# A change to a kernel

A Trainium2 kernel in raw Bass for eight cores. Each change is traced through the code before it is run; then its result is given, and at the end why.

## The inputs

From the reference program:

~~~python
D_MODEL = 1024
BATCH = 8
SEQ = 2048
DEPTH = 4
D_MIX = D_MODEL
EPS = 1e-6
GLA_HEADS = 4
GLA_DV_TOTAL = D_MIX // 2
GLA_DK_TOTAL = GLA_DV_TOTAL // 2
GLA_DK = GLA_DK_TOTAL // GLA_HEADS
GLA_DV = GLA_DV_TOTAL // GLA_HEADS
GLA_LOW_RANK = 16
GLA_GATE_NORM = 16.0
GLA_CHUNK = 64
S5_WIDTH = D_MIX // 4
S5_GROUP = 16
S5_GROUPS = S5_WIDTH // S5_GROUP
S5_STATE = 64
S5_DT_MIN = 1e-3
S5_DT_MAX = 1e-1
RG_WIDTH = D_MIX // 4
RG_HEADS = 4
RG_HEAD_DIM = RG_WIDTH // RG_HEADS
RG_CONV = 4
RG_C = 8.0
D_FF = 2816
FFN_CONV = 3
IN_SIZES = (GLA_DK_TOTAL, GLA_DK_TOTAL, GLA_DV_TOTAL, GLA_DV_TOTAL, GLA_LOW_RANK, S5_WIDTH, RG_WIDTH, RG_WIDTH)
D_IN = 2 * GLA_DK_TOTAL + 2 * GLA_DV_TOTAL + GLA_LOW_RANK + S5_WIDTH + 2 * RG_WIDTH
def setup_inputs(seed: int = 0) -> dict:
    key = jax.random.key(seed)
    ks = jax.random.split(key, 32)
    f32 = jnp.float32
    L = DEPTH
    G, P = S5_GROUPS, S5_STATE
    def nrm(k, shape, scale):
        return scale * jax.random.normal(k, shape, f32)
    def gain(k, shape):
        return 1.0 + 0.02 * jax.random.normal(k, shape, f32)
    a0 = jax.random.uniform(ks[23], (L, RG_WIDTH), f32, 0.9, 0.999)
    return {
        "x": jax.random.normal(ks[0], (BATCH, SEQ, D_MODEL), f32),
        "attn_norm": gain(ks[1], (L, D_MODEL)),
        "w_in": nrm(ks[2], (L, D_MODEL, D_IN), D_MODEL ** -0.5),
        "gla_w_gk_up": nrm(ks[3], (L, GLA_LOW_RANK, GLA_DK_TOTAL), GLA_LOW_RANK ** -0.5),
        "gla_b_gk": nrm(ks[4], (L, GLA_DK_TOTAL), 0.1),
        "gla_norm": gain(ks[5], (L, GLA_DV)),
        "s5_lambda_re": -0.5 + nrm(ks[6], (L, G, P), 0.01),
        "s5_lambda_im": jnp.pi * jnp.arange(P, dtype=f32) + nrm(ks[7], (L, G, P), 0.01),
        "s5_log_dt": jax.random.uniform(ks[8], (L, G), f32, math.log(S5_DT_MIN), math.log(S5_DT_MAX)),
        "s5_b_re": nrm(ks[9], (L, G, P, S5_GROUP), (2 * S5_GROUP) ** -0.5),
        "s5_b_im": nrm(ks[10], (L, G, P, S5_GROUP), (2 * S5_GROUP) ** -0.5),
        "s5_c_re": nrm(ks[11], (L, G, S5_GROUP, P), (2 * P) ** -0.5),
        "s5_c_im": nrm(ks[12], (L, G, S5_GROUP, P), (2 * P) ** -0.5),
        "s5_d": nrm(ks[13], (L, S5_WIDTH), 1.0),
        "s5_w_glu": nrm(ks[14], (L, S5_WIDTH, S5_WIDTH), S5_WIDTH ** -0.5),
        "s5_b_glu": nrm(ks[15], (L, S5_WIDTH), 0.01),
        "s5_norm": gain(ks[16], (L, S5_WIDTH)),
        "rg_conv_w": nrm(ks[17], (L, RG_CONV, RG_WIDTH), RG_CONV ** -0.5),
        "rg_conv_b": nrm(ks[18], (L, RG_WIDTH), 0.01),
        "rg_w_a": nrm(ks[19], (L, RG_HEADS, RG_HEAD_DIM, RG_HEAD_DIM), RG_HEAD_DIM ** -0.5),
        "rg_b_a": nrm(ks[20], (L, RG_WIDTH), 0.01),
        "rg_w_x": nrm(ks[21], (L, RG_HEADS, RG_HEAD_DIM, RG_HEAD_DIM), RG_HEAD_DIM ** -0.5),
        "rg_b_x": nrm(ks[22], (L, RG_WIDTH), 0.01),
        "rg_lambda": jnp.log(a0) - jnp.log1p(-a0),
        "rg_norm": gain(ks[24], (L, RG_WIDTH)),
        "w_out": nrm(ks[25], (L, D_MIX, D_MODEL), D_MIX ** -0.5),
        "mlp_norm": gain(ks[26], (L, D_MODEL)),
        "w_up": nrm(ks[27], (L, D_MODEL, 2 * D_FF), D_MODEL ** -0.5),
        "mlp_conv_w": nrm(ks[28], (L, FFN_CONV, D_FF), FFN_CONV ** -0.5),
        "mlp_conv_b": nrm(ks[29], (L, D_FF), 0.01),
        "w_down": nrm(ks[30], (L, D_FF, D_MODEL), D_FF ** -0.5),
        "final_norm": gain(ks[31], (D_MODEL,)),
    }
~~~

## The kernel

This version passes the check below. Parts that the changes do not touch are left out, as marked.

~~~python
import contextlib
import math
import numpy as np
import concourse.bass as bass
import concourse.mybir as mybir
from concourse.bass_utils import run_bass_kernel_spmd
F32 = mybir.dt.float32
BF16 = mybir.dt.bfloat16
I32 = mybir.dt.int32
ALU = mybir.AluOpType
AF = mybir.ActivationFunctionType
DEPTH = 4
NT = 2048
TB = 512
NBB = 4
# ... lines 16 to 28 left out
class Steps:
    def __init__(self, handle, names):
        self.h = handle
        self.place = {n: i for i, n in enumerate(names)}
        assert len(self.place) == len(names)
        self.per = len(names)
        self.n = 0
    def at(self, blk, name):
        return blk * self.per + self.place[name] + 1
    def end(self, blk):
        return (blk + 1) * self.per
    def did(self, ins, blk, name):
        assert self.n + 1 == self.at(blk, name), (self.n, blk, name)
        ins.then_inc(self.h, 1)
        self.n += 1
# ... lines 44 to 51 left out
        self.depth, self.wide = depth, wide
# ... lines 53 to 59 left out
def build_program(nlayers=DEPTH):
# ... lines 61 to 73 left out
    win_d = dram("w_in", [DEPTH, 14, 128, 8, 128])
# ... lines 75 to 79 left out
    low = lambda name, shape: nc.dram_tensor(name, shape, BF16).ap()
    win_b = low("win_b", [DEPTH, 14, 128, 8, 128])
# ... lines 82 to 92 left out
    def alloc(name, shape, dt, at=None):
# ... lines 94 to 100 left out
    def A_(name, shape, dt):
        return alloc(name, shape, dt)[0]
    xb = [A_("xb%d" % i, [128, 8, TB], F32) for i in range(3)]
    AM = A_("AM", [128, 8, TB], BF16)
    AF_ = A_("AF", [128, 8, TB], BF16)
    interm = A_("interm", [128, NJ, TB], BF16)
# ... lines 107 to 111 left out
    wct = [A_("wct%d" % i, [128, 8, 128], BF16) for i in range(4)]
    qkg0 = cur[0]
    qT = A_("qT", [128, 2, TB], BF16)
    kT = A_("kT", [128, 2, TB], BF16)
    gT = A_("gT", [128, 4, TB], BF16)
# ... lines 117 to 120 left out
    uT = A_("uT", [128, 2, TB], BF16)
    PT, _ = alloc("PT", [128, 2, TB], BF16, at=ut0)
    rx = A_("rx", [128, 2, 3 + TB], F32)
    rg0 = (cur[0] + 31) // 32 * 32
    rgT = A_("rgT", [128, 2, TB], BF16)
# ... lines 126 to 130 left out
    W2, _ = alloc("W2", [128, 8, 64], F32, at=w20)
    U = A_("U", [128, 2, 2, 128], F32)
    xc0 = cur[0]
    XC = A_("XC", [128, 2, TB], F32)
    T1 = A_("T1", [128, TB], F32)
    T2 = A_("T2", [128, TB], F32)
    Aa = A_("Aa", [128, TB], F32)
    xcb = A_("xcb", [128, TB], BF16)
    gkl = xcb
    l0 = cur[0]
    Lb = A_("Lb", [128, 2, TB], F32)
    Tc = A_("Tc", [128, 8, 64], F32)
    Ts = A_("Ts", [128, 8, 64], F32)
    s50 = cur[0]
    Gr = A_("Gr", [128, 8, 64], F32)
    Gi = A_("Gi", [128, 8, 64], F32)
    W1 = A_("W1", [128, 8, 64], F32)
    s5_end = cur[0]
    y2b, _ = alloc("y2b", [128, 2, TB], BF16, at=w20)
    YT = [Gr[:].rearrange("p a c -> p (a c)"), Gi[:].rearrange("p a c -> p (a c)")]
    W1f = W1[:].rearrange("p a c -> p (a c)")
    Rn = A_("Rn", [128, TB], F32)
    E5 = A_("E5", [128, 8, 9, 2, 32], BF16)
# ... lines 154 to 159 stand in the diff
    rgc = [A_("rgc%d" % i, [128, 16], F32) for i in range(2)]
    cst = A_("cst", [128, NCC], F32)
    identb = A_("identb", [128, 128], BF16)
    onesb = A_("onesb", [128, 128], BF16)
    segb = A_("segb", [128, TB], BF16)
# ... lines 165 to 173 left out
    gm = small[:, 0:16].rearrange("p (q n) -> p q n", n=8)
    gd = small[:, 16:34].rearrange("p (q n) -> p q n", n=9)
# ... lines 176 to 181 left out
    S = {}
# ... lines 183 to 185 left out
        S[name], o = alloc("su_" + name, shape, dt, at=o)
        assert o <= s5_end
    for n in ['dt', 'ar', 'th', 'nr', 'den', 'kr', 'ki', 'w8a', 'w8b']:
# ... lines 189 to 197 left out
    t2f = Lb[:].rearrange("p k t -> p (k t)")
    t2w = XC[:, 1, :].rearrange("p (a c) -> p a c", c=64)
    t1w = XC[:, 0, :].rearrange("p (a c) -> p a c", c=64)
    ps = nc.alloc_psum_tensor("ps", [128, 8, 512], F32)
    cmask = cst[:, CC_MASK:CC_MASK + 128]
    st = contextlib.ExitStack()
# ... lines 204 to 213 stand in the diff
    ip_pe = Steps(sem("ip_pe"), INT)
# ... lines 215 to 223 stand in the diff
                                   'o0', 'o1', 'o2', 'o3', 'o4', 'o5', ('y', 0), ('y', 1), ('gl', 0), ('gl', 1), ('n', 0), ('n', 1)])
    s5_act = Steps(sem("s5_act"), [('gelu', 0), ('gelu', 1), ('th', 0), ('th', 1), ('sq', 0), ('sq', 1), 'ln', 'ex'])
    s5_pe = Steps(sem("s5_pe"), [*[('h', a) for a in range(4)], ('y', 0), ('y', 1), ('glu', 0), ('glu', 1), 'n'])
    s5_pool = Steps(sem("s5_pool"), ['p0', 'p1', 'p2', 'p3', 'cr', 'ci', 's0', ('c', 0), ('c', 1)])
# ... lines 228 to 234 stand in the diff
                  [('sc', 2 * p), ('sc', 2 * p + 1), ('kv', p), ('O', 2 * p), ('O', 2 * p + 1), ('ss', 2 * p), ('ss', 2 * p + 1)]]])
    op_pe = Steps(sem("op_pe"), list(K8))
    op_dve = Steps(sem("op_dve"), list(K8))
    ff_pe = Steps(sem("ff_pe"), [(s, j) for j in range(NJ) for s in 'ug'] + [('d', i) for i in K8])
    ff_act = Steps(sem("ff_act"), [x for j in range(NJ) for x in ([('gelu', j - 1)] if j else []) + [('i', j)]] + [('gelu', NJ - 1)])
    ff_dve = Steps(sem("ff_dve"), [x for j in range(NJ) for x in ([('tt', j - 1)] if j else []) + [('s1', j), ('cy', j), ('ed', j), ('s2', j)]] + [('tt', NJ - 1)])
    ff_pool = Steps(sem("ff_pool"), ['e0', 'e1', 'e2', 'e3'])
    fd_dve = Steps(sem("fd_dve"), list(K8))
    cst_dve = Steps(sem("cst_dve"), ['ones', 'eps0', 'eps1', 'eps2', 'hpi', 'ln8', 'lnh', 'kt', 'e5', 's0'])
    su_dve = Steps(sem("su_dve"), ['g0', 'g1', 'g2', 'g3', 'k1', 'k2', 'nb', 'ha', 'hx', 'hg', 'tA', 'clip9', 'w8', 'ang', 'clipT',
                                   'abs9', 'absT', 'B', 'E5r', 'E5', 'Wr', 'W'])
    su_chain = Steps(sem("su_chain"), [0])
    su_act = Steps(sem("su_act"), ['e', 'l', 'dt', 'eA', 'mag', 'sn9', 'snT', 'cs9', 'csT', *[('KT', a) for a in range(4)],
                                   *[('WH', n) for n in K8]])
    su_pe = Steps(sem("su_pe"), ['KT', *[('WH', n) for n in K8]])
    su_pool = Steps(sem("su_pool"), ['Wx0'])
    cst_l, idb_l, sgb_l, pz_l, lw_l, st_l = [Loads(sem(n)) for n in ("cst_l", "idb_l", "sgb_l", "pz_l", "lw_l", "st_l")]
    low_l = [[Loads(sem("low_l%d_%d" % (l, g))) for g in range(3)] for l in range(DEPTH)]
    pl_l = [Loads(sem("pl_l%d" % i)) for i in range(2)]
    x_l = [Loads(sem("x_l%d" % i)) for i in range(3)]
    ring = lambda name, depth, wide: Ring([sem("%s_%d" % (name, i)) for i in range(2 * depth)], depth, wide)
# ... lines 256 to 259 left out
    bk_wct, bk_up, bk_wv = [[Loads(sem("%s_%d" % (n, i))) for i in range(d)] for n, d in (("bk_wct", 4), ("bk_up", 3), ("bk_wv", 1))]
# ... lines 261 to 269 left out
    WCT = 23
    nwct = lambda m, i: WCT * m + i
    IN_W = {n: i for i, n in enumerate([n for n in INT if n[0] != 'v'])}
# ... lines 273 to 285 left out
    part = lambda q: slice(2 * q, 2 * q + 2)
    def load(e, sig, out, in_):
        e.dma_start(out=out, in_=in_).then_inc(sig.h, 16)
    def kept(bk, n):
# ... lines 290 to 302 stand in the diff
            pm, pi = (w - 4) // WCT, (w - 4) % WCT
            if pi < 15:
                e.wait_ge(ip_pe.h, ip_pe.at(pm, [n for n in INT if n[0] != 'v'][pi]))
            else:
# ... lines 307 to 315 left out
    def load_wv(e, m):
        if m >= 2:
            e.wait_ge(ff_pe.h, ff_pe.end(m - 2))
        elif m == 1:
            e.wait_ge(ip_pe.h, ip_pe.at(0, 'v3'))
# ... lines 321 to 338 left out
    def load_dn(e, s, i):
        if s == 0 and i < 2:
            e.wait_ge(*kept(bk_wv, 0))
        if i >= 2:
            e.wait_ge(ff_pe.h, ff_pe.at(s, ('d', i - 2)))
        elif s + 1 < NBLK:
            e.wait_ge(ip_pe.h, ip_pe.at(s + 1, 'v3'))
        else:
            e.wait_ge(ff_pe.h, ff_pe.end(s - 1))
        load(e, dn_l.sig(8 * s + i), wdn[i % 2][:], (wdn_b if s else wdn_d)[s // NBB][i])
# ... lines 349 to 369 left out
    def tensor_program(e):
        def mm(out, lhsT, rhs, start, stop, **kw):
            return e.matmul(out, lhsT=lhsT, rhs=rhs, start=start, stop=stop, **kw)
        def norm_sum(q, src):
            if q == 0:
                e.wait_ge(cst_dve.h, cst_dve.end(0))
            if q > 0:
                e.wait_ge(nm_act.h, nm_act.at(q - 1, 'ln'))
# ... lines 378 to 413 left out
        def rg_gates(m, k):
# ... lines 415 to 419 left out
            e.wait_ge(rg_act.h, rg_act.at(m, ('xcb', k)))
            for gi in range(2):
                for hl in range(2):
                    ins = mm(ps[QS(hl), 6 + gi, :], rgw[QS(hl), gi, k, :], xcb[QS(hl), :], True, True)
                rg_pe.did(ins, m, (('gr', 'gi')[gi], k))
        def s5_h(m):
            e.wait_ge(ip_act.h, ip_act.at(m, 'x0'))
            e.wait_ge(ip_dve.h, ip_dve.at(m, 'x1'))
# ... lines 428 to 437 left out
        def s5_y(m):
            e.wait_ge(s5_dve.h, s5_dve.at(m, 'o5'))
            e.wait_ge(rg_act.h, rg_act.at(m, ('ti', 0)))
            if m > 0:
                e.wait_ge(s5_pool.h, s5_pool.at(m - 1, 's0'))
            for k in range(2):
                for tau in range(8):
                    mm(ps[:, 6 + k, tau * 64:512], KT[:, k, tau, :], uT[:, k, 0:(8 - tau) * 64], tau == 0, False, skip_group_check=True)
                for t in K8:
                    for ri in range(2):
                        for a in range(4):
                            ins = mm(ps[32 * a:32 * a + 32, 6 + k, t * 64:(t + 1) * 64], E5[:, 4 * k + a, t + 1, ri, :],
                                     S5S[:, 2 * a + k, ri, 0:64], False, t == 7 and ri == 1 and a == 3,
# ... lines 451 to 471 stand in the diff
            s5_pe.did(ins, m, 'n')
            for kk in range(2):
                e.wait_ge(rg_act.h, rg_act.at(m, ('sq', kk)))
                ins = mm(ps[:, 5, :], onesb[:], AM[:, 6 + kk, :], kk == 0, kk == 1)
            rg_pe.did(ins, m, 'n')
# ... lines 477 to 483 stand in the diff
        def ga_scores(m, p):
            for hl in range(2):
                h = 2 * p + hl
                if p == 0:
                    e.wait_ge(s5_act.h, s5_act.at(m, 'ln'))
                    e.wait_ge(rg_act.h, rg_act.at(m, 'nln'))
                else:
                    e.wait_ge(ga_dve.h, ga_dve.at(m, ('stt', hl)))
                for b in range(4):
                    tb = slice(b * 128, (b + 1) * 128)
                    ins = mm(ps[:, 4 + hl, tb], kT[QS(hl), p, tb], qT[QS(hl), p, tb], True, True)
                ga_pe.did(ins, m, ('sc', h))
        def ga_kv(m, p):
            if p == 0:
                e.wait_ge(ga_act.h, ga_act.at(m, 'kt0'))
                e.wait_ge(ga_dve.h, ga_dve.at(m, 'kt1'))
            else:
                e.wait_ge(ga_act.h, ga_act.at(m, ('ln', 1)))
# ... lines 502 to 507 left out
            ga_pe.did(ins, m, ('kv', p))
        def ga_out(m, p):
            for hl in range(2):
                h = 2 * p + hl
                e.wait_ge(ga_dve.h, ga_dve.at(m, ('m', h)))
# ... lines 513 to 515 left out
                for n in range(1 if m % NBB == 0 else 0, 8):
                    e.wait_ge(ga_act.h, ga_act.at(m, ('V', p, n)))
                    ins = mm(ps[:, 4 + hl, n * 64:(n + 1) * 64], Vb[QS(hl), n, :], qT[QS(hl), p, n * 64:(n + 1) * 64],
                             False, n == 7, skip_group_check=True)
                ga_pe.did(ins, m, ('O', h))
        def ga_ss(m, p):
            e.wait_ge(ga_dve.h, ga_dve.at(m, ('U', p, 7)))
            for hl in range(2):
                h = 2 * p + hl
                e.wait_ge(ga_act.h, ga_act.at(m, ('sq', h)))
                ins = mm(ps[:, 6 + hl, :], onesb[:], AM[:, h, :], True, True)
                ga_pe.did(ins, m, ('ss', h))
        def out_tile(m, i):
            w = nwct(m, 15 + i)
            e.wait_ge(*wct_l.landed(w))
            if i == 0:
                e.wait_ge(ga_dve.h, ga_dve.end(m))
                e.wait_ge(rg_dve.h, rg_dve.end(m))
# ... lines 534 to 536 left out
            for k in K8:
                ins = mm(ps[:, 4 + i % 4, :], wct[w % 4][:, k, :], AM[:, k, :], k == 0, k == 7)
            op_pe.did(ins, m, i)
        def mix_step(m, j):
            if j == 2:
                s5_h(m)
            for c in IN_AT.get(j, ()):
                in_tile(m, c)
            if j == 3:
                rg_gates(m, 0)
            elif j == 6:
                s5_y(m)
# ... lines 549 to 557 stand in the diff
                ga_tr(m)
                ga_scores(m, 0)
            elif j == 15:
                ga_kv(m, 0)
            elif j == 16:
# ... lines 563 to 672 left out
    def scalar_program(e):
# ... lines 674 to 678 left out
        def norm_rstd(q):
# ... lines 680 to 683 left out
            e.wait_ge(nm_act.h, nm_act.at(q, 'ln'))
# ... lines 685 to 708 left out
        def evict(m, n, out):
            e.wait_ge(ip_pe.h, ip_pe.at(m, n))
            c = INT.index(n)
            return act(out, ps[:, 4 + c % 2, :], AF.Copy)
        def ev(m, n):
            c = INT.index(n)
            bank = ps[:, 4 + c % 2, :]
            e.wait_ge(ip_pe.h, ip_pe.at(m, n))
            if n == 'u0':
                if m > 0:
                    e.wait_ge(s5_dve.h, s5_dve.end(m - 1))
                ins = e.copy(out=by_s(0), in_=rows_by_s(bank))
            elif n == 'x0':
                e.wait_ge(rg_pool.h, rg_pool.at(m, 'hist'))
                ins = e.copy(out=rx[:, 0, 3:3 + TB], in_=bank)
            elif n[0] == 'r':
                ins = act(rgT[:, int(n[1]), :], bank, AF.Gelu_apprx_tanh)
            elif n == 'q0':
                ins = e.copy(out=qT[:, 0, :], in_=bank)
            elif n == 'k0':
                ins = e.copy(out=kT[:, 0, :], in_=bank)
            elif n[0] == 'v':
                ins = e.copy(out=vtok[:, int(n[1]), :], in_=bank)
            elif n[0] == 'g' and n != 'gl':
                if int(n[1]) >= 2:
# ... lines 734 to 740 stand in the diff
            e.wait_ge(rg_dve.h, rg_dve.at(m, ('c3', k)))
            if k == 1:
                e.wait_ge(rg_pe.h, rg_pe.at(m, ('gi', 0)))
            rg_act.did(e.copy(out=xcb[:], in_=XC[:, k, :]), m, ('xcb', k))
        def rg_tanh(m, k):
            l = m // NBB
            if k == 1:
                e.wait_ge(rg_dve.h, rg_dve.at(m, ('mul', 0)))
                e.wait_ge(rg_pool.h, rg_pool.at(m, ('hl', 0)))
            e.wait_ge(rg_pe.h, rg_pe.at(m, ('gr', k)))
            rg_act.did(act(T1[:], ps[:, 6, :], AF.Tanh, scale=0.5, bias=Rc(l, R_HA + k)), m, ('tr', k))
            e.wait_ge(rg_pe.h, rg_pe.at(m, ('gi', k)))
            rg_act.did(act(T2[:], ps[:, 7, :], AF.Tanh, scale=0.5, bias=Rc(l, R_HX + k)), m, ('ti', k))
        def rg_decay(m, k):
            l = m // NBB
            e.wait_ge(rg_act.h, rg_act.at(m, ('tr', k)))
            rg_act.did(act(Aa[:], T1[:], AF.Exp, scale=Rc(l, R_K1 + k), bias=Rc(l, R_K1 + k)), m, ('ea', k))
            e.wait_ge(rg_act.h, rg_act.at(m, ('ea', k)))
            rg_act.did(act(T1[:], T1[:], AF.Exp, scale=Rc(l, R_K2 + k), bias=Rc(l, R_K2 + k)), m, ('e2', k))
        def rg_root(m, k):
            e.wait_ge(rg_dve.h, rg_dve.at(m, ('min', k)))
            rg_act.did(act(T1[:], T1[:], AF.Ln, scale=-1.0, bias=1.0), m, ('ln', k))
            e.wait_ge(rg_act.h, rg_act.at(m, ('ln', k)))
            rg_act.did(act(T1[:], T1[:], AF.Exp, scale=0.5, bias=lnh), m, ('ex', k))
        def s5_gelu(m):
            for k in range(2):
                e.wait_ge(s5_dve.h, s5_dve.at(m, ('y', k)))
                s5_act.did(act(YT[k], YT[k], AF.Gelu_apprx_tanh), m, ('gelu', k))
        def s5_tanh(m):
            l = m // NBB
            for kk in range(2):
                e.wait_ge(s5_pe.h, s5_pe.at(m, ('glu', kk)))
                if kk == 1:
                    e.wait_ge(s5_dve.h, s5_dve.at(m, ('gl', 0)))
                s5_act.did(act(W1f, ps[:, 6 + kk, :], AF.Tanh, scale=0.5, bias=Rc(l, R_HG + kk)), m, ('th', kk))
        def mix_sq(m):
            e.wait_ge(ip_pe.h, ip_pe.end(m))
            for kk in range(2):
                e.wait_ge(s5_dve.h, s5_dve.at(m, ('gl', kk)))
                s5_act.did(act(AM[:, 4 + kk, :], YT[kk], AF.Square, scale=0.5), m, ('sq', kk))
            for kk in range(2):
                e.wait_ge(rg_dve.h, rg_dve.at(m, ('mul', kk)))
                rg_act.did(act(AM[:, 6 + kk, :], XC[:, kk, :], AF.Square), m, ('sq', kk))
        def ga_gate(m):
# ... lines 785 to 791 stand in the diff
                ga_act.did(act(Lb[:, p, :], Lb[:, p, :], AF.Ln, bias=1.0), m, 'l%d' % p)
        def mix_rstd(m):
            e.wait_ge(s5_pe.h, s5_pe.at(m, 'n'))
            s5_act.did(act(W1f, ps[:, 4, :], AF.Ln, bias=epsb[256]), m, 'ln')
            e.wait_ge(rg_pe.h, rg_pe.at(m, 'n'))
            e.wait_ge(rg_pool.h, rg_pool.at(m, ('hl', 1)))
            rg_act.did(act(T1[:], ps[:, 5, :], AF.Ln, bias=epsb[256]), m, 'nln')
            e.wait_ge(s5_act.h, s5_act.at(m, 'ln'))
            s5_act.did(act(W1f, W1f, AF.Exp, scale=-0.5), m, 'ex')
            e.wait_ge(rg_act.h, rg_act.at(m, 'nln'))
            rg_act.did(act(T1[:], T1[:], AF.Exp, scale=-0.5), m, 'nex')
        def ga_r(m):
            e.wait_ge(ga_dve.h, ga_dve.at(m, 're'))
            ga_act.did(act(gr_, gr_, AF.Exp, scale=-1.0 / 16), m, 'r')
        def ga_eqk(m):
            for p in range(2):
                e.wait_ge(ga_dve.h, ga_dve.at(m, 'D%d' % p))
                ga_act.did(act(ERS[p][:], Lb[:, p, :], AF.Exp, scale=-1.0 / 16, bias=ln8), m, 'eq%d' % p)
            for p in range(2):
                e.wait_ge(ga_act.h, ga_act.at(m, 'eq%d' % p))
                ga_act.did(act(Lb[:, p, :], Lb[:, p, :], AF.Exp, scale=1.0 / 16), m, 'ek%d' % p)
        def ga_kt(m):
            e.wait_ge(ga_pe.h, ga_pe.at(m, 'tr0'))
            ga_act.did(e.copy(out=ktok[:, :, 0, :], in_=ps[:, 6, :].rearrange("p (b c) -> p b c", c=128)), m, 'kt0')
        def ga_v(m, p):
            for n in K8:
                if n == 0:
                    if p == 1:
                        e.wait_ge(ga_pe.h, ga_pe.at(m, ('O', 1)))
                    if m > 0:
                        e.wait_ge(ga_dve.h, ga_dve.at(m - 1, ('U', p, 7)))
                else:
                    e.wait_ge(ga_dve.h, ga_dve.at(m, ('U', p, n - 1)))
# ... lines 825 to 829 left out
                ga_act.did(ins, m, ('V', p, n))
        def ga_sq(m, p):
            for h in (2 * p, 2 * p + 1):
                e.wait_ge(ga_pe.h, ga_pe.at(m, ('O', h)))
                ga_act.did(act(AM[:, h, :], ps[:, 4 + h % 2, :], AF.Square), m, ('sq', h))
        def ga_rstd(m, p):
            for h in (2 * p, 2 * p + 1):
                e.wait_ge(ga_pe.h, ga_pe.at(m, ('ss', h)))
                if p == 1:
                    e.wait_ge(ga_dve.h, ga_dve.at(m, ('mul', h - 2)))
                ga_act.did(act(ERS[h % 2][:], ps[:, 6 + h % 2, :], AF.Ln, bias=epsb[128]), m, ('ln', h))
            for h in (2 * p, 2 * p + 1):
                e.wait_ge(ga_act.h, ga_act.at(m, ('ln', h)))
                ga_act.did(act(ERS[h % 2][:], ERS[h % 2][:], AF.Exp, scale=-0.5), m, ('ex', h))
        def mix_step(m, j):
            if j == 0:
# ... lines 846 to 850 left out
                ev(m, 'u0')
            elif j == 1:
                ev(m, 'x0')
            elif j == 2:
                rg_xcb(m, 0)
            elif j == 3:
                ev(m, 'r0')
# ... lines 858 to 894 stand in the diff
                ga_v(m, 0)
            elif j == 16:
                ga_sq(m, 0)
            elif j == 17:
# ... lines 899 to 918 left out
        def setup_step(l, n):
            P = l % 2
            if n == 0:
# ... lines 922 to 928 left out
                if l > 0:
                    e.wait_ge(s5_dve.h, s5_dve.end(NBB * l - 1))
                    e.wait_ge(rg_dve.h, rg_dve.end(NBB * l - 1))
# ... lines 932 to 1015 left out
    def vector_program(e):
        def tt_(out, in0, in1, op):
            return e.tensor_tensor(out=out, in0=in0, in1=in1, op=op)
# ... lines 1019 to 1036 left out
        def norm(q, src, dst, l, gcol):
            e.wait_ge(nm_act.h, nm_act.at(q, 'ex'))
            for k in K8:
                nm_dve.did(stt_(dst[:, k, :], src[:, k, :], Gc(l, gcol + k), Rn[:], ALU.mult, ALU.mult), q, k)
        def ev(m, n):
            c = INT.index(n)
            bank = ps[:, 4 + c % 2, :]
            e.wait_ge(ip_pe.h, ip_pe.at(m, n))
            if n == 'u1':
                ins = e.tensor_copy(out=by_s(1), in_=rows_by_s(bank))
            elif n == 'x1':
                e.wait_ge(rg_pool.h, rg_pool.at(m, 'hist'))
                ins = e.tensor_copy(out=rx[:, 1, 3:3 + TB], in_=bank)
            elif n == 'q1':
                ins = e.tensor_copy(out=qT[:, 1, :], in_=bank)
            elif n == 'k1':
                ins = e.tensor_copy(out=kT[:, 1, :], in_=bank)
            elif n[0] == 'v':
                ins = e.tensor_copy(out=vtok[:, int(n[1]), :], in_=bank)
            else:
                e.wait_ge(ip_act.h, ip_act.at(m, n))
                ins = stt_(gT[:, int(n[1]), :], Lb[:, c % 2, :], 1.0, bank, ALU.add, ALU.mult)
            ip_dve.did(ins, m, n)
        def conv(m, k):
            l = m // NBB
            w = lambda tap: PLc(l, PL_RCW + k * 4 + tap)
            if k == 0:
                e.wait_ge(ip_act.h, ip_act.at(m, 'x0'))
            else:
                e.wait_ge(ip_dve.h, ip_dve.at(m, 'x1'))
            rg_dve.did(ts_(XC[:, k, :], rx[:, k, 3:3 + TB], w(3), PLc(l, PL_RCB + k), ALU.mult, ALU.add), m, ('c0', k))
            for tap in range(3):
                e.wait_ge(rg_dve.h, rg_dve.at(m, ('c%d' % tap, k)))
                rg_dve.did(stt_(XC[:, k, :], rx[:, k, tap:tap + TB], w(tap), XC[:, k, :], ALU.mult, ALU.add), m, ('c%d' % (tap + 1), k))
        def rg_in(m, k):
            e.wait_ge(rg_act.h, rg_act.at(m, ('e2', k)))
            rg_dve.did(ts_(T1[:], T1[:], 0.999999, None, ALU.min), m, ('min', k))
            e.wait_ge(rg_act.h, rg_act.at(m, ('ti', k)))
            e.wait_ge(rg_dve.h, rg_dve.at(m, ('c3', k)))
            rg_dve.did(stt_(T2[:], T2[:], 1.0, XC[:, k, :], ALU.add, ALU.mult), m, ('m1', k))
        def rg_scan(m, k):
            e.wait_ge(rg_act.h, rg_act.at(m, ('ex', k)))
            e.wait_ge(rg_dve.h, rg_dve.at(m, ('m1', k)))
            rg_dve.did(tt_(T2[:], T2[:], T1[:], ALU.mult), m, ('m2', k))
            e.wait_ge(rg_dve.h, rg_dve.at(m, ('m2', k)))
            if m % NBB > 0:
                e.wait_ge(rg_pool.h, rg_pool.at(m - 1, ('hl', k)))
            rg_dve.did(scan_(T1[:], Aa[:], T2[:], hlast[:, k:k + 1] if m % NBB > 0 else 0.0), m, ('scan', k))
            e.wait_ge(rg_dve.h, rg_dve.at(m, ('scan', k)))
            e.wait_ge(ip_act.h, ip_act.at(m, 'r%d' % k))
            e.wait_ge(rg_act.h, rg_act.at(m, ('xcb', k)))
            rg_dve.did(tt_(XC[:, k, :], T1[:], rgT[:, k, :], ALU.mult), m, ('mul', k))
        def rg_n(m):
            l = m // NBB
            e.wait_ge(rg_act.h, rg_act.at(m, 'nex'))
            for k in range(2):
                rg_dve.did(stt_(AM[:, 6 + k, :], XC[:, k, :], Gc(l, G_RG + k), T1[:], ALU.mult, ALU.mult), m, ('n', k))
# ... lines 1094 to 1117 left out
        def s5_unrot(m):
# ... lines 1119 to 1130 left out
            s5_dve.did(tt_(S5S[:, :, 1, 1:65], W1[:], W2[:], ALU.add), m, 'o5')
# ... lines 1132 to 1139 left out
        def s5_gl(m):
            for kk in range(2):
                e.wait_ge(s5_act.h, s5_act.at(m, ('th', kk)))
                e.wait_ge(s5_pool.h, s5_pool.at(m, ('c', kk)))
                s5_dve.did(stt_(YT[kk], W1f, 1.0, YT[kk], ALU.add, ALU.mult), m, ('gl', kk))
        def s5_n(m):
            l = m // NBB
            e.wait_ge(s5_act.h, s5_act.at(m, 'ex'))
            for kk in range(2):
                s5_dve.did(stt_(AM[:, 4 + kk, :], YT[kk], Gc(l, G_S5 + kk), W1f, ALU.mult, ALU.mult), m, ('n', kk))
        def ga_scan(m):
            e.wait_ge(sgb_l.h, sgb_l.after(1))
            for p in range(2):
                e.wait_ge(ga_act.h, ga_act.at(m, 'l%d' % p))
                ga_dve.did(scan_(Lb[:, p, :], segb[:], Lb[:, p, :], 0.0), m, 'sc%d' % p)
        def ga_mid(m):
            Lc = Lb[:].rearrange("p q (n c) -> p q n c", c=64)
            e.wait_ge(ga_dve.h, ga_dve.at(m, 'sc1'))
            ga_dve.did(e.tensor_copy(out=gm, in_=Lc[:, :, :, 31]), m, 'gm')
            if m % NBB > 0:
                ins = e.tensor_copy(out=gd[:, :, 0:1], in_=gd[:, :, 8:9])
            else:
                ins = e.memset(gd[:, :, 0:1], 0.0)
            ga_dve.did(ins, m, 'cy')
            e.wait_ge(ga_dve.h, ga_dve.at(m, 'cy'))
            ga_dve.did(tt_(gd[:, :, 1:9], Lc[:, :, :, 63], gm, ALU.subtract), m, 'gd')
            e.wait_ge(ga_dve.h, ga_dve.at(m, 'gd'))
            ga_dve.did(tt_(gr_, gd[:, :, 0:8], gm, ALU.add), m, 're')
            for p in range(2):
# ... lines 1169 to 1179 stand in the diff
        def ga_mask(m, p):
            for hl in range(2):
                h = 2 * p + hl
                e.wait_ge(ga_pe.h, ga_pe.at(m, ('sc', h)))
                if p == 1:
                    e.wait_ge(ga_pe.h, ga_pe.at(m, ('O', hl)))
                ga_dve.did(tt_(PT[:, hl, :].rearrange("p (b c) -> p b c", c=128), ps[:, 4 + hl, :].rearrange("p (b c) -> p b c", c=128),
                               cmask.unsqueeze(1).broadcast_to([128, 4, 128]), ALU.mult), m, ('m', h))
        def ga_u(m, p):
            e.wait_ge(ga_pe.h, ga_pe.at(m, ('kv', p)))
            for n in K8:
                if n >= 1:
                    e.wait_ge(ga_act.h, ga_act.at(m, ('V', p, n - 1)))
                    e.wait_ge(ga_dve.h, ga_dve.at(m, ('U', p, n - 1)))
                kv = ps[:, 6 + n % 2, (n // 2) * 128:(n // 2 + 1) * 128]
                if n == 0 and m % NBB == 0:
                    if m > 0:
                        e.wait_ge(ga_act.h, ga_act.end(m - 1))
                    ins = e.tensor_copy(out=U[:, p, 0, :], in_=kv)
                else:
                    if n == 0:
                        e.wait_ge(ga_act.h, ga_act.at(m, 'r'))
                    ins = stt_(U[:, p, n % 2, :], U[:, p, (n + 1) % 2, :], gr_[:, p, n:n + 1], kv, ALU.mult, ALU.add)
                ga_dve.did(ins, m, ('U', p, n))
        def ga_fin(m, p):
            l = m // NBB
            for h in (2 * p, 2 * p + 1):
                e.wait_ge(ga_act.h, ga_act.at(m, ('ex', h)))
                ga_dve.did(stt_(ERS[h % 2][:], ps[:, 4 + h % 2, :], Gc(l, G_GN), ERS[h % 2][:], ALU.mult, ALU.mult), m, ('stt', h))
            for h in (2 * p, 2 * p + 1):
                e.wait_ge(ga_dve.h, ga_dve.at(m, ('stt', h)))
                ga_dve.did(tt_(AM[:, h, :], ERS[h % 2][:], gT[:, h, :], ALU.mult), m, ('mul', h))
        def out_add(m, i):
            e.wait_ge(op_pe.h, op_pe.at(m, i))
            X = xb[m % 3]
            op_dve.did(tt_(X[:, i, :], X[:, i, :], ps[:, 4 + i % 4, :], ALU.add), m, i)
        def mix_step(m, j):
            if j == 0:
# ... lines 1218 to 1221 left out
                ev(m, 'u1')
            elif j == 1:
                ev(m, 'x1')
            elif j == 2:
                conv(m, 0)
                s5_rot(m)
            elif j == 3:
# ... lines 1229 to 1268 stand in the diff
                ga_mask(m, 1)
                ga_u(m, 1)
            elif j == 20:
                ga_fin(m, 1)
# ... lines 1273 to 1275 left out
        def taps(s, j):
# ... lines 1277 to 1282 left out
            ff_dve.did(stt_(c[:, 1:TB], u[:, 0:TB - 1], w(1), c[:, 1:TB], ALU.mult, ALU.add), s, ('s1', j))
            e.wait_ge(ff_pool.h, ff_pool.at(s, 'e3'))
            ff_dve.did(e.tensor_copy(out=carry[:, j, :], in_=u[:, TB - 2:TB]), s, ('cy', j))
            e.wait_ge(ff_dve.h, ff_dve.at(s, ('s1', j)))
            ff_dve.did(tt_(c[:, 0:2], c[:, 0:2], edge[:, j, 0:2], ALU.add), s, ('ed', j))
            ff_dve.did(stt_(c[:, 2:TB], u[:, 0:TB - 2], w(0), c[:, 2:TB], ALU.mult, ALU.add), s, ('s2', j))
        def tt_up(s, j):
            e.wait_ge(ff_act.h, ff_act.at(s, ('gelu', j)))
            e.wait_ge(ff_pe.h, ff_pe.at(s, ('g', j)))
            ff_dve.did(tt_(interm[:, j, :], cv[j % 2][:], ps[:, 2 + j % 2, :], ALU.mult), s, ('tt', j))
        def down_add(s, i):
            e.wait_ge(ff_pe.h, ff_pe.at(s, ('d', i)))
            X = xb[s % 3]
            fd_dve.did(tt_(X[:, i, :], X[:, i, :], ps[:, i % 4, :], ALU.add), s, i)
# ... lines 1297 to 1471 left out
    def pool_program(e):
        def layer_loads(l):
            if l > 0:
                e.wait_ge(ga_pe.h, ga_pe.at(NBB * l - 1, 'gk1'))
# ... lines 1476 to 1481 left out
        def zero_wx(l):
            if l > 0:
                e.wait_ge(ga_dve.h, ga_dve.end(NBB * l - 1))
# ... lines 1485 to 1488 left out
        def edges(s):
# ... lines 1490 to 1492 left out
            if s % NBB == 0:
                for n in range(4):
                    if n == 3:
                        e.wait_ge(ff_pool.h, ff_pool.at(s, 'e2'))
# ... lines 1497 to 1502 left out
            ff_pool.did(e.tensor_tensor(out=edge[:, :, 2], in0=carry[:, :, 1], in1=w[:, :, 1], op=ALU.mult), s, 'e2')
            e.wait_ge(ff_pool.h, ff_pool.at(s, 'e2'))
# ... lines 1505 to 1507 left out
        def mix_step(m, j):
            if j == 0:
                if m % NBB == 0:
                    if m > 0:
                        e.wait_ge(rg_dve.h, rg_dve.end(m - 1))
                    ins = e.memset(rx[:, :, 0:3], 0.0)
                else:
                    e.wait_ge(rg_dve.h, rg_dve.end(m - 1))
                    ins = e.tensor_copy(out=rx[:, :, 0:3], in_=rx[:, :, TB:TB + 3])
                rg_pool.did(ins, m, 'hist')
            elif j == 5:
                e.wait_ge(s5_dve.h, s5_dve.at(m, ('i', 7)))
                gr, gi, tc, ts = [t[:, :, 63] for t in (Gr, Gi, Tc, Ts)]
# ... lines 1521 to 1527 left out
            elif j == 7:
# ... lines 1529 to 1534 left out
                for k in range(2):
                    e.wait_ge(s5_act.h, s5_act.at(m, ('gelu', k)))
                    s5_pool.did(e.tensor_copy(out=y2b[:, k, :], in_=YT[k]), m, ('c', k))
            elif j == 6:
                e.wait_ge(rg_dve.h, rg_dve.at(m, ('scan', 0)))
                rg_pool.did(e.tensor_copy(out=hlast[:, 0:1], in_=T1[:, TB - 1:TB]), m, ('hl', 0))
            elif j == 10:
                e.wait_ge(rg_dve.h, rg_dve.at(m, ('scan', 1)))
                rg_pool.did(e.tensor_copy(out=hlast[:, 1:2], in_=T1[:, TB - 1:TB]), m, ('hl', 1))
# ... lines 1544 to 1550 left out
        for s in range(-1, NBLK):
            m = s + 1 if s + 1 < NBLK else None
            for j in range(NJ):
# ... lines 1554 to 1558 left out
                if s == 0 and j + 2 < NJ and j > 0:
                    load_up(e, 0, j + 2)
                if m is not None:
                    mix_step(m, j)
                if m == 0:
# ... lines 1564 to 1571 stand in the diff
                load_up(e, 0, 0)
                load_up(e, 0, 1)
                for t in range(19, WCT):
                    load_wct(e, 0, t)
            for i in K8:
                if s == 0 and i < 6:
                    load_dn(e, 0, i + 2)
# ... lines 1579 to 1584 left out
    def sync_program(e):
# ... lines 1586 to 1588 left out
        tk = lambda s: slice((s % NBB) * TB, (s % NBB + 1) * TB)
# ... lines 1590 to 1595 left out
        def load_pz(l):
            if l > 0:
                e.wait_ge(rg_dve.h, rg_dve.at(NBB * l - 1, ('mul', 1)))
# ... lines 1599 to 1616 left out
        for s in range(-1, NBLK):
# ... lines 1618 to 1620 left out
            for j in range(NJ):
# ... lines 1622 to 1629 left out
                if m is not None:
                    for n in [INT[c] for c in IN_AT.get(j - 1, ())]:
                        if n[0] != 'v' and m > 0:
                            load_wct(e, m, IN_W[n] + 4)
                    for n in [INT[c] for c in IN_AT.get(j, ())]:
                        if n[0] != 'v' and m == 0:
# ... lines 1636 to 1645 stand in the diff
                    store_out((4, 9, 18).index(j))
                if s == NBLK - 1 and j == 10:
                    reload()
            for i in K8:
                if m == 0 and i in (0, 1):
# ... lines 1651 to 1665 left out
                if s > 0 and i < 6:
                    load_dn(e, s, i + 2)
# ... lines 1668 to 1739 left out
~~~

## The check

Each version is built for the chip and then run in the instruction-level simulator with its race detector on. The run must end, and the outputs must be finite and agree with the reference within bounds. A version can fail by a data race, a semaphore race, a deadlock, NaN or inf, wrong values, a read of memory that it has not written, or a refusal by the build. The simulator fills memory that was never written with NaN and refuses most reads of bytes that still belong to an earlier tile. The race detector takes semaphore waits and drains, with what follows from them, as order. Queue order serves between TensorE's matmuls and transposes, except in the row-tile case below; on another engine it does not order a compute instruction's write after an earlier compute instruction's read, whatever the distance. It also counts as data races, when nothing orders them, two engines on one PSUM bank and 32-partition quadrant, reads included; two matmuls from different row tiles of one tiling mode into one bank and quadrant; and two Pool instructions in which different Q7 cores both read or both write the same 16 partitions, the cores being counted from each operand's start partition. A wait on an engine's compute instruction covers its earlier compute instructions. Most reads of SBUF or PSUM bytes last written under another tensor's name are refused, padding included.

## Change 1, to the kernel above

~~~diff
--- before.py
+++ after.py
@@ -154,6 +154,7 @@
     WH = A_("WH", [128, 2, 8, 2, 128], BF16)
     KT = A_("KT", [128, 2, 8, 128], BF16)
     S5S = A_("S5S", [128, 8, 2, 65], BF16)
+    gkl = A_("gkl", [128, TB], BF16)
     cv = [A_("cv%d" % i, [128, TB], F32) for i in range(2)]
     pl = [A_("pl%d" % i, [128, NPL], F32) for i in range(2)]
     gains = [A_("gains%d" % i, [128, 32], F32) for i in range(2)]
@@ -204,10 +205,10 @@
     def sem(name):
         return st.enter_context(nc.semaphore(name))
     K8 = range(8)
-    INT = ['u0', 'u1', 'x0', 'x1', 'r0', 'r1', 'q0', 'q1', 'k0', 'k1', 'v0', 'v1', 'v2', 'v3', 'g0', 'g1', 'g2', 'g3', 'gl']
-    IN_AT = {0: (0, 1), 1: (2, 3), 3: (4, 5), 4: (6, 7), 5: (8, 9), 6: (10, 11), 7: (12, 13), 8: (14, 15), 9: (16, 17), 10: (18,)}
-    IN_ACT = ['u0', 'x0', 'r0', 'r1', 'q0', 'k0', 'v0', 'v2', 'g0', 'g1', 'g2', 'g3', 'gl']
-    IN_DVE = ['u1', 'x1', 'q1', 'k1', 'v1', 'v3', 'g0', 'g1', 'g2', 'g3']
+    INT = ['u0', 'u1', 'x0', 'x1', 'r0', 'r1', 'gl', 'q0', 'q1', 'k0', 'k1', 'g0', 'g1', 'g2', 'g3', 'v0', 'v1', 'v2', 'v3']
+    IN_AT = {0: (0, 1), 1: (2, 3), 3: (4, 5), 4: (6, 7, 8), 5: (9, 10), 7: (11, 12), 8: (13, 14), 9: (15,), 10: (16,), 11: (17, 18)}
+    IN_ACT = ['u0', 'x0', 'r0', 'r1', 'gl', 'q0', 'k0', 'g0', 'g1', 'g2', 'g3', 'v0', 'v2']
+    IN_DVE = ['u1', 'x1', 'q1', 'k1', 'g0', 'g1', 'g2', 'g3', 'v1', 'v3']
     nm_act = Steps(sem("nm_act"), [*K8, 'ln', 'ex'])
     nm_pe = Steps(sem("nm_pe"), ['s'])
     nm_dve = Steps(sem("nm_dve"), list(K8))
@@ -215,9 +216,9 @@
     ip_act = Steps(sem("ip_act"), IN_ACT)
     ip_dve = Steps(sem("ip_dve"), IN_DVE)
     rg_pool = Steps(sem("rg_pool"), ['hist', ('hl', 0), ('hl', 1)])
-    rg_act = Steps(sem("rg_act"), [(s, k) for k in range(2) for s in ('xcb', 'tr', 'ti', 'ea', 'e2', 'ln', 'ex')]
+    rg_act = Steps(sem("rg_act"), [('xcb', 0), ('tr', 0), ('ti', 0), ('ea', 0), ('e2', 0), ('ln', 0), ('ex', 0), ('xcb', 1), ('tr', 1), ('ti', 1), ('ea', 1), ('e2', 1), ('ln', 1), ('ex', 1)]
                    + [('sq', 0), ('sq', 1), 'nln', 'nex'])
-    rg_dve = Steps(sem("rg_dve"), [('c%d' % i, 0) for i in range(4)] + [('min', 0), ('m1', 0)] + [('c%d' % i, 1) for i in range(4)]
+    rg_dve = Steps(sem("rg_dve"), [('c%d' % i, k) for k in range(2) for i in range(4)] + [('min', 0), ('m1', 0)]
                    + [('m2', 0), ('scan', 0), ('mul', 0), ('min', 1), ('m1', 1), ('m2', 1), ('scan', 1), ('mul', 1), ('n', 0), ('n', 1)])
     rg_pe = Steps(sem("rg_pe"), [('gr', 0), ('gi', 0), ('gr', 1), ('gi', 1), 'n'])
     s5_dve = Steps(sem("s5_dve"), ['a0', 'a1', 'a2', 'a3', 'a4', 'a5', *[(s, pr) for pr in K8 for s in 'ri'],
@@ -228,7 +229,7 @@
     ga_act = Steps(sem("ga_act"), ['e0', 'e1', 'l0', 'l1', 'r', 'eq0', 'eq1', 'ek0', 'ek1', 'kt0',
                                    *[x for p in range(2) for x in [('V', p, n) for n in K8] + [('sq', 2 * p), ('sq', 2 * p + 1),
                                      ('ln', 2 * p), ('ln', 2 * p + 1), ('ex', 2 * p), ('ex', 2 * p + 1)]]])
-    ga_dve = Steps(sem("ga_dve"), ['sc0', 'sc1', 'gm', 'cy', 'gd', 're', 'D0', 'D1', 'q0', 'q1', 'k0', 'k1', 'kt1',
+    ga_dve = Steps(sem("ga_dve"), ['sc0', 'sc1', 'gm', 'cy', 'gd', 're', 'D0', 'D1', 'k0', 'k1', 'q0', 'q1', 'kt1',
                                    *[x for p in range(2) for x in [('m', 2 * p), ('m', 2 * p + 1)] + [('U', p, n) for n in K8]
                                      + [('stt', 2 * p), ('stt', 2 * p + 1), ('mul', 2 * p), ('mul', 2 * p + 1)]]])
     ga_pe = Steps(sem("ga_pe"), ['gk0', 'gk1', 'tr0', 'tr1', *[x for p in range(2) for x in
@@ -290,13 +291,13 @@
         return bk[n % len(bk)].h, bk[n % len(bk)].after(n // len(bk) + 1)
     def wct_at(m, i, wide):
         l = m // NBB
-        if i < 14:
-            return (win_d if wide else win_b)[l][i]
-        if i == 14:
+        if i == 6:
             return (wgl_d if wide else wgl_b)[l]
+        if i < 15:
+            return (win_d if wide else win_b)[l][i if i < 6 else i - 1]
         return (wout_d if wide else wout_b)[l][i - 15]
     def wct_tile(w):
-        return wct[w % 4][:, :, 0:16] if w % WCT == 14 else wct[w % 4][:]
+        return wct[w % 4][:, :, 0:16] if w % WCT == 6 else wct[w % 4][:]
     def load_wct(e, m, i):
         w = nwct(m, i)
         if w >= 4:
@@ -451,21 +452,23 @@
                                      tile_position=(0, 32 * a), skip_group_check=True)
                 s5_pe.did(ins, m, ('y', k))
         def s5_glu(m):
-            e.wait_ge(rg_act.h, rg_act.at(m, ('ti', 1)))
             for k in range(2):
                 e.wait_ge(s5_pool.h, s5_pool.at(m, ('c', k)))
             for kk in range(2):
+                e.wait_ge(ga_act.h, ga_act.at(m, 'e%d' % kk))
                 for k in range(2):
                     ins = mm(ps[:, 6 + kk, :], wglu[:, k, kk * 128:(kk + 1) * 128], y2b[:, k, :], k == 0, k == 1)
                 s5_pe.did(ins, m, ('glu', kk))
         def ga_gk(m):
             for p in range(2):
-                e.wait_ge(s5_act.h, s5_act.at(m, ('th', p)))
+                e.wait_ge(rg_act.h, rg_act.at(m, (('tr', 'ti')[p], 1)))
                 if p == 0:
                     e.wait_ge(ip_act.h, ip_act.at(m, 'gl'))
                 ins = mm(ps[:, 6 + p, :], wgk[0:16, p * 128:(p + 1) * 128], gkl[0:16, :], True, True)
                 ga_pe.did(ins, m, 'gk%d' % p)
         def mix_norm_sums(m):
+            e.wait_ge(ip_act.h, ip_act.at(m, 'v2'))
+            e.wait_ge(ip_dve.h, ip_dve.at(m, 'v3'))
             for kk in range(2):
                 e.wait_ge(s5_act.h, s5_act.at(m, ('sq', kk)))
                 ins = mm(ps[:, 4, :], onesb[:], AM[:, 4 + kk, :], kk == 0, kk == 1)
@@ -477,7 +480,7 @@
         def ga_tr(m):
             for p in range(2):
                 e.wait_ge(ga_dve.h, ga_dve.at(m, 'k%d' % p))
-                e.wait_ge(ga_act.h, ga_act.at(m, 'l%d' % p))
+                e.wait_ge(s5_act.h, s5_act.at(m, ('th', p)))
                 for b in range(4):
                     ins = mm(ps[:, 6 + p, b * 128:(b + 1) * 128], kT[:, p, b * 128:(b + 1) * 128], identb[:], True, True)
                 ga_pe.did(ins, m, 'tr%d' % p)
@@ -549,9 +552,9 @@
             elif j == 8:
                 rg_gates(m, 1)
             elif j == 9:
+                ga_gk(m)
+            elif j == 10:
                 s5_glu(m)
-            elif j == 11:
-                ga_gk(m)
             elif j == 12:
                 mix_norm_sums(m)
             elif j == 14:
@@ -734,7 +737,8 @@
                     e.wait_ge(ip_dve.h, ip_dve.at(m, 'g%d' % (int(n[1]) - 2)))
                 ins = act(Lb[:, c % 2, :], bank, AF.Tanh, scale=0.5)
             else:
-                e.wait_ge(rg_pe.h, rg_pe.at(m, ('gi', 1)))
+                if m > 0:
+                    e.wait_ge(ga_pe.h, ga_pe.at(m - 1, 'gk1'))
                 ins = e.copy(out=gkl[0:16, :], in_=ps[0:16, 4 + c % 2, :])
             ip_act.did(ins, m, n)
         def rg_xcb(m, k):
@@ -785,7 +789,7 @@
             l = m // NBB
             for p in range(2):
                 e.wait_ge(ga_pe.h, ga_pe.at(m, 'gk%d' % p))
-                e.wait_ge(ip_dve.h, ip_dve.at(m, 'g%d' % (2 + p)))
+                e.wait_ge(ip_dve.h, ip_dve.at(m, 'g3'))
                 ga_act.did(act(Lb[:, p, :], ps[:, 6 + p, :], AF.Exp, scale=-1.0, bias=Rc(l, R_NB + p)), m, 'e%d' % p)
             for p in range(2):
                 e.wait_ge(ga_act.h, ga_act.at(m, 'e%d' % p))
@@ -858,37 +862,36 @@
                 ev(m, 'r1')
                 rg_tanh(m, 0)
             elif j == 4:
+                ev(m, 'gl')
                 ev(m, 'q0')
+            elif j == 5:
                 rg_decay(m, 0)
-            elif j == 5:
                 ev(m, 'k0')
                 rg_root(m, 0)
             elif j == 6:
-                ev(m, 'v0')
                 rg_xcb(m, 1)
             elif j == 7:
-                ev(m, 'v2')
+                ev(m, 'g0')
+                ev(m, 'g1')
                 s5_gelu(m)
             elif j == 8:
-                ev(m, 'g0')
-                ev(m, 'g1')
+                ev(m, 'g2')
+                ev(m, 'g3')
                 rg_tanh(m, 1)
             elif j == 9:
-                ev(m, 'g2')
-                ev(m, 'g3')
+                ev(m, 'v0')
+                rg_decay(m, 1)
+                ga_gate(m)
+                rg_root(m, 1)
+            elif j == 10:
                 s5_tanh(m)
-            elif j == 10:
-                ev(m, 'gl')
-                rg_decay(m, 1)
-                rg_root(m, 1)
             elif j == 11:
+                ev(m, 'v2')
                 mix_sq(m)
-                ga_gate(m)
             elif j == 12:
+                ga_r(m)
+                ga_eqk(m)
                 mix_rstd(m)
-                ga_r(m)
-            elif j == 13:
-                ga_eqk(m)
             elif j == 14:
                 ga_kt(m)
             elif j == 15:
@@ -1169,11 +1172,11 @@
                 ga_dve.did(tt_(Lc[:, p], Lc[:, p], gm[:, p, :].unsqueeze(2).broadcast_to([128, 8, 64]), ALU.subtract), m, 'D%d' % p)
         def ga_qk(m):
             for p in range(2):
+                e.wait_ge(ga_act.h, ga_act.at(m, 'ek%d' % p))
+                ga_dve.did(tt_(kT[:, p, :], kT[:, p, :], Lb[:, p, :], ALU.mult), m, 'k%d' % p)
+            for p in range(2):
                 e.wait_ge(ga_act.h, ga_act.at(m, 'eq%d' % p))
                 ga_dve.did(tt_(qT[:, p, :], qT[:, p, :], ERS[p][:], ALU.mult), m, 'q%d' % p)
-            for p in range(2):
-                e.wait_ge(ga_act.h, ga_act.at(m, 'ek%d' % p))
-                ga_dve.did(tt_(kT[:, p, :], kT[:, p, :], Lb[:, p, :], ALU.mult), m, 'k%d' % p)
         def ga_kt(m):
             e.wait_ge(ga_pe.h, ga_pe.at(m, 'tr1'))
             ga_dve.did(e.tensor_copy(out=ktok[:, :, 1, :], in_=ps[:, 7, :].rearrange("p (b c) -> p b c", c=128)), m, 'kt1')
@@ -1229,40 +1232,40 @@
                 s5_scan(m)
             elif j == 4:
                 ev(m, 'q1')
-                rg_in(m, 0)
                 conv(m, 1)
             elif j == 5:
                 s5_unrot(m)
+                rg_in(m, 0)
                 ev(m, 'k1')
             elif j == 6:
                 rg_scan(m, 0)
-                ev(m, 'v1')
             elif j == 7:
                 s5_y(m)
-                ev(m, 'v3')
-            elif j == 8:
                 ev(m, 'g0')
                 ev(m, 'g1')
-            elif j == 9:
+            elif j == 8:
                 ev(m, 'g2')
                 ev(m, 'g3')
+            elif j == 9:
+                rg_in(m, 1)
+            elif j == 10:
+                ev(m, 'v1')
+                ga_scan(m)
+                rg_scan(m, 1)
                 s5_gl(m)
-            elif j == 10:
-                rg_in(m, 1)
-                rg_scan(m, 1)
             elif j == 11:
-                ga_scan(m)
-            elif j == 12:
                 ga_mid(m)
+                ev(m, 'v3')
             elif j == 13:
-                s5_n(m)
-                rg_n(m)
                 ga_qk(m)
             elif j == 14:
                 ga_kt(m)
                 ga_mask(m, 0)
             elif j == 15:
                 ga_u(m, 0)
+            elif j == 16:
+                s5_n(m)
+                rg_n(m)
             elif j == 17:
                 ga_fin(m, 0)
             elif j == 18:
@@ -1564,8 +1567,8 @@
                     for n in [INT[c] for c in IN_AT.get(j - 1, ())]:
                         if n[0] != 'v':
                             load_wct(e, 0, IN_W[n] + 4)
-                if s == 0 and j in (10, 15):
-                    load_dn(e, 0, j // 5 - 2)
+                if s == 0 and j in (12, 16):
+                    load_dn(e, 0, j // 4 - 3)
                 if s > 0:
                     copy_step(s, j)
             if s == -1:
@@ -1636,10 +1639,10 @@
                             keep_wct(e, IN_W[n])
                         elif n == 'v0' and m == 0:
                             keep_wv(e)
-                if j in (10, 15) and s > 0:
-                    if j == 10 and (s == 1 or s % NBB == 0):
+                if j in (12, 16) and s > 0:
+                    if j == 12 and (s == 1 or s % NBB == 0):
                         e.wait_ge(low_l[s // NBB][2].h, low_l[s // NBB][2].after(LOW_GROUPS[2]))
-                    load_dn(e, s, j // 5 - 2)
+                    load_dn(e, s, j // 4 - 3)
                 if s >= 0 and s % NBB == 2 and j == 15 and s // NBB + 1 < nlayers:
                     load_pz(s // NBB + 1)
                 if s == NBLK - 1 and j in (4, 9, 18):
~~~

### Trace

1. The diff, hunk by hunk:
 - `gkl` gets its own [128, 512] bf16 tile, 1024 B per partition, instead of `gkl = xcb`.
 - `INT`, `IN_AT`, `IN_ACT` and `IN_DVE` are reordered: gl becomes c = 6, q/k are 7–10, g 11–14, v 15–18.
 - `rg_act` is spelled out, `rg_dve` moves conv 1 before min/m1 0, and `ga_dve` swaps k and q.
 - `wct_at` and `wct_tile` put gl at index 6.
 - PE: `s5_glu` waits e0/e1, `ga_gk` waits tr/ti 1, `mix_norm_sums` waits v2/v3, `ga_tr` waits th. gk moves to j = 9, glu to j = 10 (banks 6, 7).
 - ACT: gl eviction waits gk1(m-1), `ga_gate` waits g3, and the schedule moves.
 - DVE: k before q in `ga_qk`, and the schedule moves (s5_n, rg_n to j = 16).
 - Pool and SP: the `load_dn` points move from 10, 15 to 12, 16.

2. Does the new weight numbering fetch the right tiles? `IN_W` gives u0..r1 = 0–5, gl = 6, q0 = 7, g3 = 14. `wct_at` returns `win[i]` for 0–5, wgl for 6, and `win[i-1]` = 6–13 for 7–14. The old q0 was index 6 and g3 index 13, so the tiles agree. `wct_tile` narrows index 6 to 16 columns, matching `ps[0:16, ...]`.

3. Do the asserts in `did` hold? ACT issues u0, x0, r0, r1, gl, q0, k0, g0–g3, v0, v2, equal to `IN_ACT`. DVE issues u1, x1, q1, k1, g0–g3, v1, v3, equal to `IN_DVE`. `rg_dve`: c·0 at j = 2, c·1 at 4, min/m1 0 at 5, m2/scan/mul 0 at 6, min/m1 1 at 9, m2/scan/mul 1 at 10, n at 16; this is the new list. `rg_act`: xcb/tr/ti 0, ea..ex 0 at 5, xcb 1 at 6, tr/ti at 8, ea..ex at 9, sq at 11, nln/nex at 12. `ga_dve` gets k0, k1, q0, q1 as listed. PE's `ip_pe` climbs 0..18 through `IN_AT`. No assert fires.

4. Banks 4 and 5: gl is c = 6, bank 4, and `ev` uses the same `c % 2`. v2 is c = 17, bank 5; v3 is c = 18, bank 4. The norm sums write 4 and 5, and the two added waits on `'v2'` and `'v3'` order that. `in_tile`'s own wait for bank reuse is not printed.

5. Banks 6 and 7: gates 1, gk, glu, tr follow one another. gk p waits `('tr','ti')[p], 1`, the readers of 6 and 7. glu kk waits `'e%d' % kk`, the reader of gk. tr p waits `('th', p)`, the reader of glu. Each overwrite follows the previous reader.

6. Lb: g0 and g2 now use half 1, g1 and g3 half 0. `ga_gate` overwrites half 0, last read by g3, and half 1, last read by g2. Waiting `'g3'` for both p covers g2 as well, as an earlier DVE instruction. `t2f` also names Lb, but its uses are not printed.

7. Is `gkl` safe? Rows 0:16 are written by ACT's gl copy, and gk reads only `gkl[0:16, :]` after `ip_act.at(m, 'gl')`. The next block's write waits `ga_pe.at(m - 1, 'gk1')`. xcb no longer shares those bytes; xcb 1 still waits `('gi', 0)`.

8. Deadlock: PE j = 4 now has three tiles, and q1 (bank 4) needs gl evicted by ACT in that same j. ACT's first mixing action at j = 4 is `ev(m, 'gl')`, which needs only the PE tile and an old gk1. The relative position of the FFN work inside a step is not printed. For j = 9: PE v0 then gk; ACT v0, decay, gate, root; DVE min 1 after e2. For j = 10: glu after e1, th after glu, gl after th, while `ga_scan` needs l1 from j = 9. The printed parts show no cycle.

9. The delayed readers: s5_n and rg_n read W1f, YT, XC and T1 at j = 16. ACT's setup waits `s5_dve.end` and `rg_dve.end`, and the next block's u0 waits `s5_dve.end(m - 1)`. `out_tile` waits `ga_dve.end(m)`, which is later on DVE than s5_n. `load_dn` still gives i = 0 and 1 (12//4-3, 16//4-3), after v3 of j = 11.

10. Which waits relied on the old order of gk and glu? The pool's `layer_loads(l)` waits only `ga_pe.at(NBB * l - 1, 'gk1')` in its printed lines. Before, gk was at j = 11 and glu at j = 9, so gk1 was the last PE reader among the rgw, wglu and wgk users, and this wait covered glu. Now gk1 is at j = 9 and glu at j = 10: `lhsT`=`wglu[:, k, ...]` is read after the increment that the pool waits for.

11. Is wglu among these loads? The load lines after the wait are not printed. Neither `ga_gk` nor the printed `s5_glu` waits any load of wgk or wglu, so both appear to ride on one earlier wait. `lw_l` is a single counter of loads, and gk1 is the natural choice only as a last reader of the whole group. The inference is strong but not certain.

12. Does something else order it? For l = 1, m = 3, the pool's waits after its j = 7 work include `('scan', 1)` at j = 10. DVE now issues rg_scan(1) before `s5_gl`, so scan 1 follows l1 and e1 but not glu. On PE, glu 0 and glu 1 come after gk1 and are not covered. `zero_wx` waits `ga_dve.end`, which would cover glu if it came before the loads; the call order is not printed. The Trainium skill's page on DMA says the completion semaphore is the ordering a kernel author has. A DMA released by gk1 has none against a later matmul read.

13. A smaller one: `load_pz` waits `('mul', 1)`, which used to follow `s5_gl` on DVE and now precedes it. Its target is not printed, so bytes that glu or gl still use would matter.

14. Weighing: numbering, banks, gkl and Lb hold on the printed lines. The expected first failure is the reload of the layer weights at a layer's end, where the gk1 wait has stopped covering `s5_glu`: a data race on wglu, if wglu is in that group and the pool has met no later wait. Failing that, the version would be expected to pass.

Verdict before the run: it fails with a data race (chance of passing: 37 in 100).

### Result

The version failed with a data race.

~~~text
RaceCondition: Single-core race (core 0)
READ(qT_59) without proper synchronization with prior op WRITE(qT_59) which is DVE instruction #167, but this READ is only synchronized with DVE instructions through #166.
Prior Instruction I-28659 : DVE TensorTensor out=[dt.bfloat16@qT_59_set:[[1024, 128], [1, 512]]] in=[dt.bfloat16@qT_59_set:[[1024, 128], [1, 512]], dt.float32@Aa_76_set:[[512, 128], [1, 512]]] op=AluOpType.mult  update:S[ga_dve]++1
Current Instruction I-724 :  PE Matmult out=[dt.float32@ps_set+2048:[[4096, 128], [1, 128]]] in=[dt.bfloat16@qT_59_set:[[1024, 64], [1, 128]], dt.bfloat16@kT_60_set:[[1024, 64], [1, 128]]] start_tensor_calc=True stop_tensor_calc=True tile_size=(64, 128) tile_position=(0, 0) 
~~~

## Trying a fix

The message names PE's first score matmul, which reads `kT` and `qT` into bank 4, and DVE #167, which writes `qT` from `Aa`; PE is ordered only through #166. `ga_qk` now issues k0, k1, q0, q1, so #166 is k1 and #167 is q0. Of DVE's steps `ga_tr` waits only `'k%d'`, and `ga_scores` at p == 0 waits only ACT. In the old order k1 covered both q steps. The swap set it off. The score matmul needs q0, so the wait belongs there; `ga_tr` reads no `qT`. Two similar covers moved: `layer_loads` waits gk1, now before `s5_glu`, and `load_pz` waits `('mul', 1)`, now before `s5_gl`. Their targets are left out, so races there are only likely; waits on glu 1 and gl 1 restore the old cover.

~~~diff
--- before.py
+++ after.py
@@ -489,4 +489,5 @@
                 h = 2 * p + hl
                 if p == 0:
+                    e.wait_ge(ga_dve.h, ga_dve.at(m, 'q0'))
                     e.wait_ge(s5_act.h, s5_act.at(m, 'ln'))
                     e.wait_ge(rg_act.h, rg_act.at(m, 'nln'))
@@ -1476,5 +1477,5 @@
         def layer_loads(l):
             if l > 0:
-                e.wait_ge(ga_pe.h, ga_pe.at(NBB * l - 1, 'gk1'))
+                e.wait_ge(s5_pe.h, s5_pe.at(NBB * l - 1, ('glu', 1)))
             load(e, lw_l, wgk[0:16, :], wgk_d[l])
             for gi, wd in enumerate((rwa_d, rwx_d)):
@@ -1599,5 +1600,5 @@
         def load_pz(l):
             if l > 0:
-                e.wait_ge(rg_dve.h, rg_dve.at(NBB * l - 1, ('mul', 1)))
+                e.wait_ge(s5_dve.h, s5_dve.at(NBB * l - 1, ('gl', 1)))
             e.dma_start(out=pz[:], in_=pz_d[l]).then_inc(pz_l.h, 16)
         def store_out(n):
~~~

The q0 wait orders the scores after #167. Scores at p == 1 wait `('stt', hl)`, later than q1, and `ga_out` waits the masks. No cycle appears: beside k0 and k1, which `ga_tr` already waits for, q0 needs eq0 only. glu 1 comes after gk1 on PE, and gl 1 after mul 1 on DVE, so both replacements keep the former cover; neither needs the later loads. No count or space changes. The remaining risk is a second hidden race in left-out bank or weight waits. Chance of passing: 76 in 100.

The patched version deadlocked.

~~~text
DeadlockException: Deadlock detected!
simulate(): machine quiescent with 5 timeline(s) still parked — deadlock:
  Core 0: DVE waits for ACT, ACT waits for DVE.
  Core 0: DVE is stuck at I-30116 (EventSemaphore, just before kernel.py:1022): ff_act (Sem120) is 117 and must be >= 118. ACT I-24055 (Activation, kernel.py:679) would add 1, but comes 4 instructions after I-24051, where ACT is stuck; 586 more instructions would add to it.
  Core 0: ACT is stuck at I-24051 (EventSemaphore, just before kernel.py:679): s5_dve (Sem110) is 134 and must be >= 136. DVE I-30186 (TensorScalarPtr, kernel.py:1028) would add 1, but comes 70 instructions after I-30116, where DVE is stuck; 409 more instructions would add to it.
[cut]
~~~

### A second try, on top of the first

The first race is gone; the run now reaches layer 1's setup, where a fault that it hid shows. `s5_dve` counts 34 steps a block, so 134 is `('gl', 1)` of block 3 and 136 is `end(3)`, which both `s5_n` steps must supply. ACT needs it, likely in `setup_step(1, 0)`, whose printed wait is `s5_dve.end(NBB * l - 1)`. DVE waits for `ff_act` 118: at 44 steps a block, that is `('gelu', 14)` of s = 2, which ACT issues only after its parked wait. The change moved `s5_n` and `rg_n` from j = 13 to j = 16, behind that DVE wait, which closes the cycle. They must precede it. Placing them after `ga_qk` at j = 13 keeps k and q first and supplies `rg_dve.end` too; the setup wait must stay.

~~~diff
--- before.py
+++ after.py
@@ -1260,4 +1260,6 @@
             elif j == 13:
                 ga_qk(m)
+                s5_n(m)
+                rg_n(m)
             elif j == 14:
                 ga_kt(m)
@@ -1265,7 +1267,4 @@
             elif j == 15:
                 ga_u(m, 0)
-            elif j == 16:
-                s5_n(m)
-                rg_n(m)
             elif j == 17:
                 ga_fin(m, 0)
~~~

At j = 13 both steps need only `mix_rstd` and `ga_eqk`, which ACT issues at j = 12, so DVE reaches `end(3)` before waiting for gelu 14. The order within each `Steps` list is unchanged, and k1 now precedes the ends that setup waits for, which protects `Lb` further. The remaining risk is a later race at the layer boundary that no run has reached yet. Chance of passing: 80 in 100.

The patched version passed the check.

The pass confirms q0's wait and the return of `s5_n` and `rg_n` to j = 13 together; the patched version was not run on a chip. Both faults are cured. Given up is the deferral to j = 16, though the steps stay behind `ga_qk`. The first try said that the targets of the two loads are left out; its own diff shows in part what they are, since `load_pz` fills `pz` and `layer_loads` begins with `wgk` and goes on to `rwa_d` and `rwx_d`. Whether wglu is among the layer loads, and which steps use `pz`, is not printed. The waits on glu 1 and gl 1 therefore remain guesses: no run tested them alone or showed a race there, so they may be more order than needed.

## Why change 1 failed

Two rules decide it. The first comes from the check: a wait on an engine's compute instruction covers that engine's earlier compute instructions, not its later ones. In the passing kernel q0 and q1 were issued before k0 and k1, so the wait of `ga_tr` on k1 covered both for the scores that follow it on PE. The change issues k0 and k1 first, so k1 no longer covers q0 or q1. The waits of `ga_scores` on 'ln' and 'nln' depend on neither.

The second fault follows from each engine taking its instructions in order: work that another engine waits for must not stand behind a wait on that engine's later work. At j = 13, `s5_n` and `rg_n` were issued by DVE before it waited for gelu 14, so both ends were reached before the setup of layer 1 needed them.

A chip is exposed to the race too: the Trainium skill's architecture page says engines run in parallel and synchronize only through semaphores, so PE could read q before it is scaled. How often that would happen was not measured.

The trace in hindsight. Right outcome, wrong cause: the race named was a reload of wglu, but the message names qT, DVE against PE. Step 3 held the deciding fact, "`ga_dve` gets k0, k1, q0, q1 as listed", but used it only for the asserts; step 5 checked `ga_tr` for banks alone, and `ga_scores` was never examined.

Step 9 held the deciding fact of the deadlock, that ACT's setup waits `s5_dve.end` and `rg_dve.end`, beside the move to j = 16. It read those waits only as protection of the delayed readers and did not ask whether DVE could still reach the ends.

Step 14 is false in two places: "The expected first failure is the reload" is contradicted by the first message, and "Failing that, the version would be expected to pass" by the missing q0 wait and by the deadlock.

Steps 10 to 12 rested on left-out load lines and a guess about what they reload. No run reported a race there, and the patched version replaces the `gk1` wait, so its pass does not show that a reload of wglu was at fault.

To carry over. When a change reorders steps on one engine, list every wait elsewhere on a step that used to come after a moved one, and check each later read or write that relied on it to cover the steps now issued after it. When it delays a step, also find every wait for that step or for its block's end, and check that nothing now in front of the step needs work behind that wait.
